# A change to a kernel

A Trainium2 kernel in raw Bass. Each change is traced through the code before it is run; then its result is given, and at the end why.

## The inputs

From the reference program:

~~~python
D_MODEL = 1024
BATCH = 1
SEQ = 256
DEPTH = 2
HEAD_DIM = 64
ATT_HEADS = D_MODEL // HEAD_DIM
ATT_WIDTH = ATT_HEADS * HEAD_DIM
ROT_DIM = HEAD_DIM // 4
ROPE_THETA = 500000.0
DILATED_PATTERNS = ((128, 1), (512, 4), (2048, 16))
MAX_REACH = 2048
Q_BLOCK = 128
SSM_WIDTH = D_MODEL // 2
SSM_GROUP = 16
SSM_GROUPS = SSM_WIDTH // SSM_GROUP
SSM_STATE = 64
POOL_WIDTH = 2 * D_MODEL
POOL_WINDOWS = (2, 4, 8, 16)
POOL_GROUP = POOL_WIDTH // len(POOL_WINDOWS)
EVEN_IN = 4 * ATT_WIDTH + 2 * SSM_WIDTH
EVEN_OUT = ATT_WIDTH + SSM_WIDTH
ODD_IN = 2 * POOL_WIDTH
N_EVEN = (DEPTH + 1) // 2
N_ODD = DEPTH // 2
RMS_EPS = 1e-6
RET_HEAD_DIM = 128
RET_WIDTH = D_MODEL // 2
RET_HEADS = RET_WIDTH // RET_HEAD_DIM
HGRN_HEAD_DIM = 128
HGRN_WIDTH = D_MODEL - RET_WIDTH
HGRN_HEADS = HGRN_WIDTH // HGRN_HEAD_DIM
MIX_WIDTH = RET_WIDTH + HGRN_WIDTH
IN_WIDTHS = [RET_WIDTH] * 4 + [HGRN_WIDTH] * 5
IN_COLS = sum(IN_WIDTHS)
RET_CHUNK = 128
HGRN_CHUNK = 64
ROPE_BASE = 10000.0
def setup_inputs(seed=0):
    out = dict(first_inputs(seed))
    for name, value in second_inputs(seed + 1).items():
        if name != "x":
            out[name + "_2"] = value
    return out
def setup_inputs(seed=0):
    import zlib
    import numpy as np
    out = dict(_drawn_inputs(seed))
    spreads = {}
    factors = {'ssm_a_re': 8.0,
     'ssm_glu_b': 5.917,
     'norm1_g_2': 2.822,
     'ret_norm_g_2': 6.363,
     'hgrn_norm_g_2': 6.573,
     'lower_bounds_2': 8.0,
     'norm2_g_2': 4.292,
     'final_norm_g_2': 2.832}
    for name, (base, spread) in spreads.items():
        noise = np.random.default_rng([zlib.crc32(name.encode()), seed]).standard_normal(out[name].shape)
        drawn = base * np.exp(spread * noise) if base else spread * noise
        out[name] = __import__('jax').numpy.asarray(drawn.astype(out[name].dtype))
    for name, factor in factors.items():
        out[name] = (out[name] * factor).astype(out[name].dtype)
    return out
~~~

## The kernel

This version passes the check below. Parts that the changes do not touch are left out, as marked.

~~~python
# ... lines 1 to 5 stand in the diff
F32 = mybir.dt.float32
F32R = mybir.dt.float32r
U8 = mybir.dt.uint8
ALU = mybir.AluOpType
ACT = mybir.ActivationFunctionType
X = mybir.AxisListType.X
P = 128
S = 256
D = 1024
NT = S // P
DC = D // P
HEADS, HD = 16, 64
ROT = HD // 4
SSM_W, SSM_G, SSM_H, SSM_N = 512, 32, 16, 64
SSM_TILES = SSM_G * SSM_N // P
SL = 4
SB = S // SL
WINDOWS = (2, 4, 8, 16)
POOL_W = 2048
RH, RD = 4, 128
LEVELS = 8
NE, CAP, FF = 16, 32, 1024
EPS = 1e-6
RING = 6
EXTRA, EXTRA_AT = 4, 3584
# ... lines 31 to 59 left out
def constants():
    con = np.zeros((P, NCON), np.float32)
    put = lambda name, a: con.__setitem__((slice(None), slice(*CON[name])), np.asarray(a, np.float32).reshape(P, -1))
# ... lines 63 to 65 left out
    mult = (d <= 128).astype(float) + ((d % 4 == 0) & (d <= 512)) + ((d % 16 == 0) & (d <= 2048))
# ... lines 67 to 80 left out
    put("quarter", np.full((P, 1), 0.25))
    put("round", np.full((P, 1), ROUND))
    put("unround", np.full((P, 1), -ROUND))
# ... lines 84 to 106 left out
        self.eng, self.sem, self.n = eng, sem, 0
# ... lines 108 to 115 left out
def build(nc, a, out):
    with ExitStack() as ctx:
        def sb(name, shape, dt=F32):
            return ctx.enter_context(nc.sbuf_tensor(name, shape, dt))
        def sem(name):
            return ctx.enter_context(nc.semaphore(name))
        WORK = 17920
        BOARD = WORK + DC * S
        shared = [("ring", [P, RING, SLOT]), ("xs", [P, NT, D]), ("board", [P, BOARD])]
        with ExitStack() as names:
            ring, xs, board = [names.enter_context(nc.sbuf_tensor(n, shape, F32)) for n, shape in shared]
# ... lines 127 to 130 left out
        row = sb("row", [P, D])
# ... lines 132 to 135 left out
        rstd = sb("rstd", [P, NT])
        DP = [ctx.enter_context(nc.psum_tensor(f"dense{i}", [P, 2, 512], F32)) for i in range(2)]
        WB = [ctx.enter_context(nc.psum_tensor(f"bank{i}", [P, 512], F32)) for i in range(4)]
        def vc(name, c=None):
            lo, hi = VEC[name]
            return vec[:, lo:hi] if c is None else vec[:, lo + c:lo + c + 1]
# ... lines 142 to 171 left out
        bmat = xs[:, 0, :].rearrange("p (t f m) -> p t f m", f=2, t=SSM_TILES)
        cmat = xs[:, 1, :].rearrange("p (f t m) -> p f t m", f=2, t=SSM_TILES)
        within = [xs[:, 1, P * t:P * t + P] for t in range(8)] + [area(16896 + P * t, "p (n) -> p n", n=P) for t in range(8)]
# ... lines 175 to 178 left out
        by_im = row[:].rearrange("p (f t m) -> p f t m", f=2, t=SSM_TILES)
        steps = row[:].rearrange("p (t b) -> p t b", t=SSM_TILES)
# ... lines 181 to 190 left out
        attT = xs[:].rearrange("p i (c s) -> p (i c) s", s=S)
# ... lines 192 to 221 left out
        kdiag = xs[:, 0, :].rearrange("p (h s) -> p h s", h=RH)
        kmix = [xs[:, 0, :], xs[:, 1, :]]
# ... lines 224 to 227 left out
        mix = xs
# ... lines 229 to 231 left out
        at = [0]
# ... lines 233 to 244 left out
        wselT = next_area("p (i s) -> p i s", i=NT, s=P)
# ... lines 246 to 248 left out
        ye = next_area("p (n) -> p n", n=256)
# ... lines 250 to 264 left out
        def by_columns(w, rows, lo, n):
            return w[0:rows, lo:lo + n].rearrange("(k p) n -> p k n", p=P), rows // P, n
# ... lines 267 to 269 left out
        for lo in (4096, 0, 512, 1024, 1536, 2048, 2560, 4608, None, 3072, 3584):
            units.append(by_columns(a["ssm_glu_w"][0], SSM_W, 0, 512) if lo is None else by_columns(wi, D, lo, 512))
# ... lines 272 to 290 left out
        landed = [sem(f"landed{i}") for i in range(RING + EXTRA)]
# ... lines 292 to 297 left out
        for u in range(len(units)):
            extra = [extra_slot(u - m) for m in MOE if 0 <= u - m < 6 * NE and extra_slot(u - m) is not None]
# ... lines 300 to 304 left out
        SWITCH = place[LAST_X + 1]
        def ring_slot(t):
            turn = (t - SWITCH) % RING
            return t % (RING - 1) if t < SWITCH else RING - 1 if turn == RING - 1 else (SWITCH + turn) % (RING - 1)
# ... lines 309 to 325 left out
        def slot_mem(s):
            return ring[:, s, :] if s < RING else board[:, EXTRA_AT + (s - RING) * SLOT:EXTRA_AT + (s - RING + 1) * SLOT]
# ... lines 328 to 345 left out
        x_ready = sem("x_ready")
# ... lines 347 to 354 left out
        full_ready = sem("full_ready")
# ... lines 356 to 396 left out
        out_sent = sem("out_sent")
# ... lines 398 to 421 left out
        lg_exp = sem("lg_exp")
        aff_sb = sem("aff_sb")
        aff_ps = sem("aff_ps")
        slot_sb = sem("slot_sb")
        slot_ps = sem("slot_ps")
        sel_ready = sem("sel_ready")
        zero_set = sem("zero_set")
        csel_sb = sem("csel_sb")
        wsel_sb = sem("wsel_sb")
        gt_ps = sem("gt_ps")
        ge_ps = sem("ge_ps")
        ge_sb = sem("ge_sb")
        xe_ps = sem("xe_ps")
        xe_sb = sem("xe_sb")
        gt_sb = sem("gt_sb")
        sg_sb = sem("sg_sb")
        hid_sb = sem("hid_sb")
        ht_ps = sem("ht_ps")
        ht_sb = sem("ht_sb")
# ... lines 441 to 446 stand in the diff
        PICKED = range(1, LEVELS - 2)
        PLAIN = [0, LEVELS - 2, LEVELS - 1, LEVELS]
        LP = 2 * len(PLAIN)
        block = ctx.enter_context(nc.Block())
        @block.sync
        def _(sp):
            sp.dma_start(vec[:], a["vectors"]).then_inc(vec_in, 16)
            for i in range(NT):
                sp.dma_start(x[:, i, :], a["x"][0][i * P:(i + 1) * P, :]).then_inc(x_in[i], 16)
            sp.dma_start(con[:], a["constants"]).then_inc(small_in, 16)
            def load(u):
                src, k, n = units[u]
                if free_at(place[u]):
                    sp.wait_ge(unit_done, free_at(place[u]))
                sp.dma_start(slot_of(u), src).then_inc(landed[slot_no[u]], 16)
            for u in range(FIRST2[0]):
                load(u)
            for l in range(2):
                for u in range(FIRST2[l], OUT2[l]):
                    load(u)
                halves = [a[n][l].rearrange("e (p k) n -> e p k n", k=DC) for n in ("w_gate_2", "w_up_2")]
                down = a["w_down_2"][l].rearrange("e (q p b) n -> e p q b n", p=P, b=2)
                def load_moe(e, j, turn=None):
                    u = MOE[l] + j
                    s = slot_no[u]
                    if turn is not None:
                        sp.wait_ge(unit_done, turn * (6 * TURN_E) + (u - WHEEL + 1))
                    elif j > ONCE:
                        sp.wait_ge(unit_done, u - (WHEEL if j - ONCE > WHEEL else WHEEL + 1) + 1)
                    elif s >= RING:
                        if s == RING:
                            sp.wait_ge(gm_sb, 4 * (l + 1))
                        sp.wait_ge(*((unit_done, OUT2[l] + 1), (rp_ps, RH * (l + 1)), (ho_ps, l + 1), (lg_ps, l + 1))[s - RING])
                    else:
                        sp.wait_ge(unit_done, free_at(place[u]))
                    j = j % 6
# ... lines 483 to 488 stand in the diff
                        dst = slot_mem(s).rearrange("p (q n) -> p q n", q=2)
                    sp.dma_start(dst, src).then_inc(landed[s], 16)
                load_moe(0, 2)
                for u in range(OUT2[l], MOE[l]):
                    load(u)
                load_moe(0, 3)
                for j in range(6 * (HEAD_E + TURN_E)):
                    if j not in (2, 3):
                        load_moe(j // 6, j)
                with sp.Fori(1, TURNS) as turn:
                    for j in range(6 * HEAD_E, 6 * (HEAD_E + TURN_E)):
                        load_moe(turn * TURN_E + j // 6, j, turn)
# ... lines 501 to 509 stand in the diff
            g = nc.gpsimd
            gp.wait_ge(x_in[0], 16)
            gp.dma_start(b_rows, a["ssm_b"].rearrange("p (c f n) -> p c f n", c=4, f=2)).then_inc(bmat_in, 16)
            lo, hi = VEC["ssm_d"]
            for i in range(SL):
                gp.dma_start(skip[32 * i:32 * i + 32, :].rearrange("p (j c) -> p j c", j=4),
                             a["vectors"][:, lo:hi].rearrange("(j m) c -> m j c", j=4)).then_inc(skip_in, 16)
            gp.wait_ge(xt_ps, 4)
            gp.dma_start(cmat, a["ssm_c"].rearrange("p (f t m) -> p f t m", f=2, t=SSM_TILES)).then_inc(cmat_in, 16)
            for w, t in enumerate((q_tok, k_tok)):
                gp.wait_ge(dense_out, 3 + 2 * w)
                hv = t.rearrange("p i (h c) -> p i h c", c=HD)
                for i in range(NT):
                    x1, x2 = hv[:, i, :, 0:8], hv[:, i, :, 8:16]
                    cc = cn("rope_c").rearrange("p (i c) -> p i c", i=NT)[:, i:i + 1, :].to_broadcast([P, HEADS, 8])
                    ss = cn("rope_s").rearrange("p (i c) -> p i c", i=NT)[:, i:i + 1, :].to_broadcast([P, HEADS, 8])
                    t4 = [rtmp[:, n * P:(n + 1) * P].rearrange("p (h c) -> p h c", c=8) for n in range(4)]
                    own.go(g.tensor_tensor(t4[0], x1, cc, ALU.mult))
                    own.go(g.tensor_tensor(t4[1], x2, ss, ALU.mult))
# ... lines 529 to 534 left out
            gp.dma_start(row[:], a["post_norm"][0:1, :].partition_broadcast(P)).then_inc(row_in, 16)
# ... lines 536 to 540 left out
            gp.dma_start(row[:], a["post_norm"][1:2, :].partition_broadcast(P)).then_inc(row_in, 16)
            gp.wait_ge(x_ready, 4)
            n_rot = 0
            for l in range(2):
                for w, t in enumerate((rq_tok, rk_tok)):
                    gp.wait_ge(dense_out, 26 + 11 * l + (1, 8)[w])
                    hv = t.rearrange("p i (h c) -> p i h c", c=RD)
                    for i in range(NT):
# ... lines 549 to 551 left out
                        t4 = [row[:, n * 256:(n + 1) * 256].rearrange("p (h c) -> p h c", c=64) for n in range(4)]
# ... lines 553 to 569 left out
            gp.dma_start(row[:], a["final_norm_g_2"].rearrange("(o n) -> o n", o=1).partition_broadcast(P)).then_inc(row_in, 16)
        @block.scalar
        def _(act):
# ... lines 573 to 576 left out
            def rms(i, src):
                own.link(s.activation(xs[:, i, :], src, ACT.Square, accum_out=ssq[:, i:i + 1]))
# ... lines 579 to 591 left out
            def rms_halves(i, of, first, second):
                act.wait_ge(*first)
                own.link(s.activation(xs[:, i, 0:512], of[:, 0, :], ACT.Square, accum_out=stat[:, 7, 0:1]))
                own.go(s.activation(stat[:, 7, 1:2], stat[:, 7, 0:1], ACT.Identity, scale=1.0 / D, bias=eps[:]))
                act.wait_ge(*second)
                own.link(s.activation(xs[:, i, 512:1024], of[:, 1, :], ACT.Square, accum_out=ssq[:, i:i + 1]))
                s.activation(std[:, i:i + 1], ssq[:, i:i + 1], ACT.Sqrt, scale=1.0 / D, bias=stat[:, 7, 1:2]).then_inc(std_ready, 1)
            def gain_high(i, at):
                for half in range(2):
                    c = slice(4 * half, 4 * half + 4)
                    act.wait_ge(gained, 2 * (at + i) + half + 1)
                    s.activation(xT_r[:, c, i * P:(i + 1) * P], xs[:].rearrange("p i (c s) -> p c i s", c=DC)[:, c, i, :],
                                 ACT.Copy).then_inc(gain_hi, 1)
            def tok_out(u, dst, lo, scale=1.0, d=None):
                act.wait_ge(unit_done, u + 1)
                s.activation(dst[:, :, lo:lo + 512], DP[u % 2 if d is None else d][:], ACT.Copy, scale=scale).then_inc(dense_out, 1)
            def t_out(u, dst, c0, func=ACT.Copy, d=None):
                act.wait_ge(unit_done, u + 1)
                s.activation(dst[:, c0:c0 + 4, :], DP[u % 2 if d is None else d][:].rearrange("p b (c s) -> p (b c) s", c=2),
# ... lines 611 to 662 left out
            def high_part(u):
                act.wait_ge(landed[slot_no[u]], 16 * count_in[u])
# ... lines 665 to 695 left out
            for b in range(8):
                act.wait_ge(qk_ps, b + 1)
                dst = (qT if b < 4 else kT)[:, 2 * (b % 4):2 * (b % 4) + 2, :]
                s.activation(dst, WB[b % 4][:].rearrange("p (c s) -> p c s", c=2), ACT.Copy).then_inc(qk_sb, 1)
# ... lines 700 to 735 left out
            for g, more in enumerate(((24, 25), (26,), (27,), ())):
                for u in more:
# ... lines 738 to 747 left out
            for l in range(2):
# ... lines 749 to 768 left out
                def plain(n):
# ... lines 770 to 772 left out
                    for tl in range(NT):
                        src = WB[2 * (n % 2) + tl][:].rearrange("p (h t) -> p h t", h=RH)
                        if n in (0, LEVELS):
                            s.activation((cross if n else pairs)[:, tl], src, ACT.Copy).then_inc(lv_plain, 1)
                            continue
                        half = 1 << (n - 1)
                        for at in range(0, P, half):
                            rows, other = slice(at, at + half), slice(at ^ half, (at ^ half) + half)
                            ins = s.activation(pairs[rows, tl, :, other], src[rows, :, other], ACT.Copy)
# ... lines 782 to 826 left out
                for i in range(NT):
                    s.activation(affe[:, i, :], WB[0][:, NE * i:NE * i + NE], ACT.Exp, scale=rstd[:, i:i + 1],
                                 bias=stat[:, 5, i:i + 1], accum_out=stat[:, 6, i:i + 1]).then_inc(lg_exp, 1)
                with act.Fori(0, NE) as e:
# ... lines 831 to 833 left out
                    s.activation(wselT, WB[1][:, 256:512].rearrange("p (i s) -> p i s", i=NT), ACT.Copy).then_inc(gt_sb, 1)
# ... lines 835 to 841 left out
        def _(dve):
            own = Chain(dve, dve_own)
            v = nc.vector
            tt, ts, stt = v.tensor_tensor, v.tensor_scalar, v.scalar_tensor_tensor
            v.memset(eps[:], EPS).then_inc(eps_set, 1)
            count = {"std": 0, "xt": 0, "hi": 0}
            def inverse(i):
                count["std"] += 1
                dve.wait_ge(std_ready, count["std"])
                own.link(v.reciprocal(rstd[:, i:i + 1], std[:, i:i + 1]))
            def normalise(i):
                inverse(i)
                for b in range(2):
                    half = slice(512 * b, 512 * b + 512)
                    ts(xs[:, i, half], x[:, i, half], rstd[:, i:i + 1], None, ALU.mult).then_inc(xs_ready, 1)
            def gain_out(i, name, low=None):
                for half in range(2):
                    count["xt"] += 1
                    dve.wait_ge(xt_ps, count["xt"])
                    g = vc(name)[:, 4 * half:4 * half + 4].unsqueeze(2).to_broadcast([P, 4, P])
                    if low is not None:
                        c = slice(4 * half, 4 * half + 4)
                        tt(xs[:].rearrange("p i (c s) -> p c i s", c=DC)[:, c, i, :],
# ... lines 865 to 868 left out
                for half in range(2 if low is not None else 0):
                    count["hi"] += 1
                    dve.wait_ge(gain_hi, count["hi"])
                    c = slice(4 * half, 4 * half + 4)
                    tt(low[:, c, i, :], xs[:].rearrange("p i (c s) -> p c i s", c=DC)[:, c, i, :],
                       xT_r[:, c, i * P:(i + 1) * P].bitcast(F32), ALU.subtract).then_inc(xT_ready, 1)
            def norm_between(k, name):
                dve.wait_ge(row_in, 16 * k)
                for i in range(NT):
                    inverse(i)
                    for b in range(2):
                        half = slice(512 * b, 512 * b + 512)
                        ins = stt(xs[:, i, half], DP[i][:, b, :], rstd[:, i:i + 1], row[:, half], ALU.mult, ALU.mult)
# ... lines 882 to 886 left out
                        tt(x[:, i, half], x[:, i, half], xs[:, i, half], ALU.add).then_inc((sum_half, x_ready)[b], 1)
# ... lines 888 to 896 left out
            own.link(stt(sm(3), sm(3), 1.0, sm(1), ALU.add, ALU.mult))
# ... lines 898 to 902 left out
            own.link(stt(sm(12), sm(11), -6.28125, sm(7), ALU.mult, ALU.add))
            own.link(stt(sm(12), sm(11), -(2 * math.pi - 6.28125), sm(12), ALU.mult, ALU.add))
# ... lines 905 to 918 left out
            own.link(stt(sm(5), sm(6), 1.0, sm(5), ALU.add, ALU.mult))
# ... lines 920 to 956 left out
            own.link(stt(z[:, 1], by_im[:, 0], -1.0, by_re[:, 1], ALU.mult, ALU.subtract))
# ... lines 958 to 979 left out
            def states(c):
                here = slice(4 * SB * c, 4 * SB * (c + 1))
# ... lines 982 to 1004 left out
            def low_part(u, quarter=None):
                dve.wait_ge(hi_done, SPLIT.index(u) + 1)
                hi, lo = slot_of(u, True)
                if quarter is None:
                    tt(lo, slot_of(u), hi.bitcast(F32), ALU.subtract).then_inc(lo_done, 1)
                    return
                k = slice(units[u][1] * quarter // 4, units[u][1] * (quarter + 1) // 4)
# ... lines 1012 to 1018 left out
            for t in range(SSM_TILES):
                dve.wait_ge(within_ps, t // 4 + 1)
                stt(within[t], ident, skip[:, 4 * (t % 4) + t // 4:4 * (t % 4) + t // 4 + 1], WB[2 + t // 4 % 2][:, P * (t % 4):P * (t % 4) + P], ALU.mult,
# ... lines 1022 to 1035 left out
            def gated_heads(b):
                both = slice(2 * b, 2 * b + 2)
# ... lines 1038 to 1084 left out
            for g in range(4):
                low_part(16 + g)
                for b in range(2):
                    n = 2 * g + b
                    dve.wait_ge(mix_sb, n + 1)
                    c = slice(2 * n, 2 * n + 2)
# ... lines 1091 to 1094 left out
            for g, more in enumerate(((24, 25), (), (26,), ())):
                for u in more:
# ... lines 1097 to 1099 left out
                for c in range(4):
                    ins = stt(gT[:, 4 * g + c, :], d[:, c // 2, (c % 2) * S:(c % 2 + 1) * S], vc("pscale", 4 * g + c),
                              gT[:, 4 * g + c, :], ALU.mult, ALU.mult).then_inc(gated, 1)
                dve.wait_ge(g_hi_done, g + 1)
                c = slice(4 * g, 4 * g + 4)
# ... lines 1105 to 1110 left out
            for l in range(2):
# ... lines 1112 to 1129 left out
                def pick(n):
                    dve.wait_ge(lv_ps, 9 * l + n + 1)
                    for tl in range(NT):
                        src = WB[2 * (n % 2) + tl][:].rearrange("p (h t) -> p h t", h=RH)
                        m = masks[:, n:n + 1, :].to_broadcast([P, RH, P])
                        v.copy_predicated(pairs[:, tl], m, src).then_inc(lv_sb, 1)
# ... lines 1136 to 1182 left out
                def merge(k):
                    gain, gate = ((f"ret_{l}", rgT), (f"hgrn_{l}", hgT))[k]
                    for b in range(2):
                        dve.wait_ge(gm_ps, 4 * l + 2 * (1 - k) + b + 1)
                        both = slice(4 * k + 2 * b, 4 * k + 2 * b + 2)
                        for c in range(2):
                            own.go(stt(mT[:, 4 * k + 2 * b + c, :], WB[2 * (1 - k) + b][:, c * S:(c + 1) * S],
# ... lines 1190 to 1203 left out
                def add_half(i, b):
                    half = slice(512 * b, 512 * b + 512)
# ... lines 1206 to 1220 left out
                stt(stat[:, 5, 0:2], stat[:, 4, 0:2], -1.0, rstd[:], ALU.mult, ALU.mult).then_inc(lg_max, 1)
# ... lines 1222 to 1224 left out
                ts(xs[:, 1, :], x[:, 1, :], rstd[:, 1:2], None, ALU.mult).then_inc(xs_ready, 2)
# ... lines 1226 to 1250 left out
                def expert_out(e):
                    dve.wait_ge(unit_done, e * 6 + (MOE[l] + 6))
                    v.tensor_copy(ye, WB[3][:, 0:256]).then_inc(ye_sb, 1)
                def choose(e):
                    dve.wait_ge(wsel_sb, e * 2 + 2 * NE * l)
                    tt(csel, slot[:, :, bass.ds(e, 1)].to_broadcast([P, NT, CAP]),
                       cn("slots").unsqueeze(1).to_broadcast([P, NT, CAP]), ALU.is_equal).then_inc(csel_sb, 1)
                dve.wait_ge(sel_ready, l + 1)
                chosen_rows(0)
                expert_input(0)
                choose(1)
                with dve.Fori(0, NE - 2) as e:
                    hidden(e)
                    chosen_rows(e + 1)
                    expert_out(e)
                    expert_input(e + 1)
                    choose(e + 2)
                hidden(NE - 2)
                chosen_rows(NE - 1)
                expert_out(NE - 2)
# ... lines 1271 to 1279 stand in the diff
                if l == 0:
                    rows_of = lambda c, i: xs[:].rearrange("p i (c s) -> p c i s", c=DC)[:, c, i, :]
                    for i in range(NT):
                        dve.wait_ge(x_ready, 8 + 2 * i)
                        normalise(i)
                        for half in range(2):
                            count["xt"] += 1
                            dve.wait_ge(xt_ps, count["xt"])
                            c = slice(4 * half, 4 * half + 4)
                            tt(rows_of(c, i), WB[2 * i + half][:].rearrange("p (c s) -> p c s", c=4),
                               vc("n1_1")[:, c].unsqueeze(2).to_broadcast([P, 4, P]), ALU.mult).then_inc(full_ready, 1)
                    dve.wait_ge(full_ready, 4)
                    for i in range(NT):
                        for half in range(2):
                            c = slice(4 * half, 4 * half + 4)
                            hi = xT_r[:, c, i * P:(i + 1) * P]
                            own.link(v.tensor_copy(hi, rows_of(c, i)))
                            tt(x_lo2[:, c, i, :], rows_of(c, i), hi.bitcast(F32), ALU.subtract).then_inc(xT_ready, 1)
                else:
                    dve.wait_ge(x_ready, 16)
# ... lines 1300 to 1306 stand in the diff
            def arrived(u):
                if u in SPLIT:
                    pe.wait_ge(lo_done, vector_lows(u))
                else:
                    pe.wait_ge(landed[slot_no[u]], 16 * count_in[u])
            def ahead(slots, n):
                if n < len(slots):
                    for step in slots[n]:
                        step()
            def products(o, x_parts, y_parts, start, stop):
                mm(o, x_parts[0], y_parts[0], start=start, stop=False)
                mm(o, x_parts[0], y_parts[1], start=False, stop=False)
                return mm(o, x_parts[1], y_parts[0], start=False, stop=stop)
            def token_unit(u, act_T, d, slots=()):
                w = slot_of(u, u in SPLIT)
                nk = units[u][1]
                arrived(u)
                for i in range(NT):
                    for k in range(nk):
                        if k % (nk // 2) == 0:
# ... lines 1327 to 1330 left out
                        else:
                            last = mm(d[:, i, :], act_T[:, k, i, :], w[:, k, :], start=k == 0, stop=k == nk - 1)
                last.then_inc(unit_done, 1)
            def t_unit(u, act_T, d, slots=()):
# ... lines 1335 to 1337 left out
                for c in range(4):
                    ahead(slots, c)
                    for k in range(nk):
# ... lines 1341 to 1346 left out
                        last = mm(d[:, c // 2, (c % 2) * S:(c % 2 + 1) * S], w[:, k, c * P:(c + 1) * P],
                                  act_T[:, k, :], start=k == 0, stop=k == nk - 1)
                last.then_inc(unit_done, 1)
            def rows_unit(u, act_T, first, last_unit, slots=(), late=(), tiles=(0, 1)):
                w = slot_of(u, u in SPLIT)
                arrived(u)
                for at, i in enumerate(tiles):
                    for n in range(2):
                        ahead(slots, 2 * at + n)
                        for k in range(4):
# ... lines 1357 to 1363 left out
                            last = mm(DP[i][:, n, :], act_T[k][:, i * P:(i + 1) * P], w[:, k, 512 * n:512 * n + 512],
# ... lines 1365 to 1370 left out
            count = {"xs": 0, "xT": 0, "full": 0}
            def transpose_x(i):
                transpose_rows(xs, i)
            def transpose_rows(rows, i):
                for half in range(2):
                    if rows is xs:
                        count["xs"] += 1
                        pe.wait_ge(xs_ready, count["xs"])
                    for c in range(4):
                        last = tr(WB[2 * i + half][:, c * P:(c + 1) * P],
                                  rows[:, i, (4 * half + c) * P:(4 * half + c + 1) * P], ident)
                    last.then_inc(xt_ps, 1)
            def tile_in_xT():
                count["xT"] += 2
                pe.wait_ge(xT_ready, count["xT"])
# ... lines 1386 to 1388 left out
            tile_in_xT()
            tile_in_xT()
# ... lines 1391 to 1398 left out
            def blocks(_):
                pe.wait_ge(dense_out, 1)
                pe.wait_ge(bmat_sb, 2)
                for c in range(4):
                    for i in range(SL):
                        for j in range(4):
                            r = slice(32 * j, 32 * j + 32)
                            last = mm(WB[j][32 * i:32 * i + 32, SB * c:SB * c + SB], ident[r, r],
# ... lines 1407 to 1418 left out
            def within_blocks(c):
# ... lines 1420 to 1425 left out
                for t in tiles_of(c):
                    o = WB[2 + c % 2][:, P * (t % 4):P * (t % 4) + P]
                    for i in range(1, SL):
                        mm(o[32 * i:32 * i + 32, 0:32 * i], bmat[:, t, 0, :], cn("none")[:, 0:32 * i], start=True, stop=True)
                    for f in range(2):
                        for i in range(SL):
                            last = mm(o[32 * i:32 * i + 32, 32 * i:P], bmat[:, t, f, :], cpow[f][:, t, 0:P - 32 * i],
                                      start=f == 0, stop=f == 1, skip_group_check=True)
                last.then_inc(within_ps, 1)
            def drives(c):
# ... lines 1436 to 1439 left out
                for f in range(2):
                    for t in tiles_of(c):
                        last = mm(WB[c % 2][:, (4 * f + t % 4) * SB:(4 * f + t % 4 + 1) * SB], bpow[f][:, t, :],
                                  u_blocks[:, t, :], start=True, stop=True)
                last.then_inc(drive_ps, 1)
            def outputs(c):
# ... lines 1446 to 1451 left out
                for t in tiles_of(c):
                    o, at = WB[2 + c % 2][:, SB * (t % 4):SB * (t % 4) + SB], SB * (t % 4)
                    mm(o, within[t], u_blocks[:, t, :], start=True, stop=False, skip_group_check=True)
                    for f in range(2):
                        last = mm(o[:, 1:SB], cpow[f][:, t, :], state[c % 2][:, f, at:at + SB - 1], start=False, stop=f == 1,
                                  skip_group_check=True)
                last.then_inc(y_ps, 1)
            def by_token(_):
                pe.wait_ge(yb_sb, 4)
                pe.wait_ge(drive_used, 4)
                for c in range(4):
                    for j in range(4):
                        for i in range(SL):
                            t, r = 4 * c + j, slice(32 * i, 32 * i + 32)
                            last = mm(WB[i][32 * j:32 * j + 32, SB * c:SB * c + SB], ident[r, r], y_blocks[r, t, :],
# ... lines 1467 to 1469 left out
            def qk_transposes(b):
                src = q_tok if b < 4 else k_tok
# ... lines 1472 to 1476 left out
                for c in range(2):
                    for i in range(NT):
                        ch = 2 * (b % 4) + c
                        last = tr(WB[b % 4][:, (2 * c + i) * P:(2 * c + i + 1) * P], src[:, i, ch * P:(ch + 1) * P], ident)
                last.then_inc(qk_ps, 1)
            def scores(n):
# ... lines 1483 to 1486 left out
                for q, cols, keys in ((slice(0, P), slice(0, P), slice(0, P)), (slice(P, S), slice(P, 3 * P), slice(0, S))):
                    for h in range(2):
                        r = slice(64 * h, 64 * h + 64)
                        last = mm(WB[h][:, cols], qT[r, n, q], kT[r, n, keys], start=True, stop=True)
                last.then_inc(sc_ps, 1)
            def turned(n):
# ... lines 1493 to 1496 left out
                for h in range(2):
                    for k in range(3):
                        last = mm(WB[2 + h][:, k * P:(k + 1) * P], esc[:, h, k, :], scale[:, h, (k + 1) // 2, :], start=True,
                                  stop=True)
                last.then_inc(et_ps, 1)
            def values(n):
                pe.wait_ge(et_sb, 2 * n + 2)
                for i, j, k, start, stop in ((0, 0, 0, True, True), (1, 0, 1, True, False), (1, 1, 2, False, True)):
                    for h in range(2):
                        r, at = slice(64 * h, 64 * h + 64), (2 * n + h) * HD
                        last = mm(WB[2 + i][r, 3 * P:4 * P], v_tok[:, j, at:at + HD], escT[:, h, k, :], start=start, stop=stop,
                                  skip_group_check=True)
# ... lines 1509 to 1512 left out
            def at(step, n):
                return lambda: step(n)
# ... lines 1515 to 1517 left out
            for m in range(1, 11):
# ... lines 1519 to 1527 left out
                elif m == 7:
# ... lines 1529 to 1542 left out
            tile_in_xT()
            pe.wait_ge(pool_in, 16)
            def pooled(g):
                pe.wait_ge(dense_out, 16 + g + 1)
                for b in range(2):
# ... lines 1548 to 1550 left out
                    for c in range(2):
                        ch = 4 * g + 2 * b + c
                        o = WB[n % 4][:, c * S:(c + 1) * S]
                        mm(o, u_tok[:, 0, ch * P:(ch + 1) * P], poolm[:, g, 0:S], start=True, stop=False)
                        last = mm(o[:, P:S], u_tok[:, 1, ch * P:(ch + 1) * P], poolm[:, g, S:3 * P], start=False,
                                  stop=True)
                    last.then_inc(mix_ps, 1)
            for g in range(4):
# ... lines 1559 to 1562 left out
                token_unit(14 + g, (xT_r, x_lo), DP[g % 2], [[], [at(pooled, g - 1)], [], []] if g else
                           [[], [at(transpose_x, 1)], [tile_in_xT], []])
            for g in range(4):
                pe.wait_ge(dense_out, 16 + 4 + g - 1)
                t_unit(18 + g, (xT_r, x_lo), DP[g % 2], [[], [at(pooled, 3)], [], []] if g == 0 else ())
            for g in range(4):
                if g < 2:
                    pe.wait_ge(dense_out, 16 + 8 - 1 + g)
                else:
                    pe.wait_ge(gated, 4 * (g - 1))
                pe.wait_ge(mix_lo_done, 2 * g + 2)
                c = slice(4 * g, 4 * g + 4)
                t_unit(22 + g, (mix_hi[:, c, :], mix_lo[:, c, :].rearrange("p c (i s) -> p c i s", i=NT)), DP[g % 2])
            pe.wait_ge(gated, 12)
            for n in range(4):
                pe.wait_ge(g_lo_done, n + 1)
                rows_unit(26 + n, [[t[:, 4 * n + c, :] for c in range(4)] for t in (g_hi, g_lo)], n == 0, n == 3,
                          [[], [], [lambda: pe.wait_ge(gated, 16)], []] if n == 0 else ())
            for l in range(2):
                u, DO = FIRST2[l], 26 + 11 * l
# ... lines 1583 to 1590 stand in the diff
                        pe.wait_ge(km_ready, (LEVELS - 1) * l + n)
                    if n >= 2 and n - 2 in PLAIN:
                        pe.wait_ge(lv_plain, LP * l + 2 * (PLAIN.index(n - 2) + 1))
                    elif n >= 2:
                        pe.wait_ge(lv_sb, 2 * (len(PICKED) * l + n - 2))
                    for tl in range(NT):
                        for h in range(RH):
                            o = WB[2 * (n % 2) + tl][:, h * P:(h + 1) * P]
                            here = h * S + tl * P
                            if n == 0:
                                x_, y_ = kdiag[:, h, tl * P:(tl + 1) * P], qs[:, h, tl * P:(tl + 1) * P]
                            elif n == LEVELS:
                                t = 1 - tl
                                x_, y_ = k2[:, tl, h, tl * P:(tl + 1) * P], q2[:, t, h * S + t * P:h * S + (t + 1) * P]
                            else:
                                half = 1 << (n - 1)
                                x_ = kmix[n % 2][:, here:here + P]
                                y_ = bass.AP(tensor=q2.tensor, offset=Q2_AT + here, ap=[
                                    [BOARD, P], [2 * half, P // (2 * half)], [RH * S + half, 2], [1, half]])
                                o = o.rearrange("p (m r n) -> p m r n", r=2, n=half)
                            last = mm(o, x_, y_, start=True, stop=True)
                    last.then_inc(lv_ps, 1)
                def hgrn_out():
                    pe.wait_ge(lv_plain, LP * (l + 1))
                    for j in range(NT):
                        for h in range(RH):
                            o, c = WB[2 + j][:, h * P:(h + 1) * P], slice(h * P, (h + 1) * P)
                            mm(o, pairs[:, j, h, :], v2_tok[:, j, c], start=True, stop=False)
                            last = mm(o, cross[:, 1 - j, h, :], v2_tok[:, 1 - j, c], start=False, stop=True)
# ... lines 1620 to 1629 left out
                def ret_scores(h):
# ... lines 1631 to 1634 left out
                    for i in range(NT):
                        last = mm(WB[h % 2][:, i * S:(i + 1) * S], rkT[:, h, i * P:(i + 1) * P], rqT[:, h, :],
                                  start=True, stop=True)
                    last.then_inc(rs_ps, 1)
                def ret_out(h):
# ... lines 1640 to 1643 left out
                    for j in range(NT):
                        for i in range(NT):
                            last = mm(WB[2 + j][:, h * P:(h + 1) * P], rsc[h % 2][:, i, j * P:(j + 1) * P],
# ... lines 1647 to 1661 left out
                        last = tr(WB[2 * i + half][:, c * P:(c + 1) * P], x[:, i, (4 * half + c) * P:(4 * half + c + 1) * P], ident)
                    last.then_inc(xt_ps, 1)
                def first_rows():
                    for half in range(2):
                        rows_half(0, half)
                def logits(i, half):
                    count["xT"] += 1
                    pe.wait_ge(xT_ready, count["xT"])
                    for k in range(4 * half, 4 * half + 4):
                        last = mm(WB[0][:, NE * i:NE * i + NE], xT[:, k, i * P:(i + 1) * P], wr[:, l, k, :], start=k == 0,
                                  stop=k == DC - 1)
                    return last
                def first_logits():
                    for half in range(2):
                        logits(0, half)
                    rows_half(1, 0)
                read_out = (1, 2, 4, 6, 7, 8, 9, 10, 11)
                ahead_of = {4: [[], [], [at(level, 0)], [at(level, 1)]],
                            5: [[at(level, 2)], [at(level, 3)], [at(level, 4)], [at(level, 5)]],
                            6: [[at(level, 6)], [at(level, 7)], [at(level, 8)], [hgrn_out]],
# ... lines 1682 to 1688 stand in the diff
                    if n == 1 and l == 1:
                        tile_in_xT()
                        tile_in_xT()
                    if n >= 2:
                        pe.wait_ge(dense_out, DO + read_out[n - 2])
                    if u + n in WHOLE:
                        token_unit(u + n, xs[:].rearrange("p i (c s) -> p c i s", c=DC), DP[n % 2], ahead_of.get(n, ()))
                        continue
                    (token_unit if n in (0, 4, 5, 6) else t_unit)(u + n, (xT_r, x_lo2), DP[n % 2], ahead_of.get(n, ()))
                def bank_read():
                    pe.wait_ge(dense_out, DO + 11)
                pe.wait_ge(dense_out, DO + 10)
                pe.wait_ge(router_in, 32)
                for n in range(2):
                    pe.wait_ge(gm_sb, 4 * l + 2 * (n + 1))
                    chunks = range(4 - 4 * n, 8 - 4 * n)
                    rows_unit(OUT2[l] + n, [[t[:, c, :] for c in chunks] for t in (m_hi, m_lo)], n == 0, n == 1,
                              [[], [], [bank_read, at(mix_transposes, 0)], []] if n == 0 else [[], [], [], [first_rows]],
                              [[], [], [], [first_logits]] if n else (), (0, 1) if n else (1, 0))
                rows_half(1, 1)
# ... lines 1709 to 1711 left out
                yb = [DP[r // 2][:, r % 2, :] for r in range(4)]
                def zero(rounds):
                    for _ in range(rounds):
                        for r in range(4):
                            last = mm(yb[r], zeros[:, 0:P], zeros, start=True, stop=True)
# ... lines 1717 to 1727 left out
                count["xs"] += 2 * NT
                def gather(e):
                    if isinstance(e, int) and e == 0:
                        pe.wait_ge(xs_ready, count["xs"])
                    pe.wait_ge(csel_sb, e + (NE * l + 1))
                    for i in range(NT):
                        for q in range(4):
                            last = mm(WB[3][32 * q:32 * q + 32, 256:512].rearrange("p (b m) -> p b m", b=2), csel[:, i, :],
                                      xs[:, i, :].rearrange("p (m q b) -> p q b m", q=4, b=2)[:, q], start=i == 0,
                                      stop=i == 1, skip_group_check=True)
# ... lines 1738 to 1743 left out
                def expert(e, j0, turn=None, more=True):
                    one = e + (NE * l + 1)
                    def in_place(j):
                        s = slot_no[MOE[l] + j0 + j]
                        had = 16 * count_in[MOE[l] + j0 + j]
                        pe.wait_ge(landed[s], had if turn is None else turn * (16 * (6 * TURN_E // WHEEL)) + had)
                        return slot_mem(s)
                    pe.wait_ge(xe_sb, one)
                    for j in range(4):
                        w = in_place(j)
                        for k in range(4):
                            for q in range(4):
                                last = mm(WB[0][32 * q:32 * q + 32, 256 * (j % 2):256 * (j % 2) + 256],
                                          xeT[:, 4 * (j // 2) + k, :], w[:, k * D + 256 * q:k * D + 256 * q + 256],
                                          start=j == 0 and k == 0, stop=j >= 2 and k == 3, skip_group_check=True)
                        last.then_inc(unit_done, 1)
                    if more:
                        gather(e + 1)
                    pe.wait_ge(wsel_sb, e * 2 + (2 * NE * l + 2))
                    for i in range(NT):
                        last = tr(WB[1][:, 256 + i * P:256 + (i + 1) * P], wsel[:, i].rearrange("p q c -> p (q c)"), ident)
                    last.then_inc(gt_ps, 1)
                    pe.wait_ge(hid_sb, one)
                    for b in range(2):
                        last = tr(WB[2][:, b * P:(b + 1) * P], hid[:, :, b], ident)
                    last.then_inc(ht_ps, 1)
                    pe.wait_ge(ht_sb, one)
                    if more:
                        pe.wait_ge(ge_sb, one + 1)
                    for j in range(2):
                        w = in_place(4 + j)
# ... lines 1775 to 1780 stand in the diff
                                              w[:, at:at + 256], start=q == 0 and b == 0, stop=q == 3 and b == 1,
                                              skip_group_check=True)
                        last.then_inc(unit_done, 1)
                    pe.wait_ge(gt_sb, one)
# ... lines 1785 to 1795 stand in the diff
                for e in range(HEAD_E):
                    expert(e, 6 * e)
                with pe.Fori(0, TURNS) as turn:
                    for r in range(HEAD_E, HEAD_E + TURN_E):
                        expert(turn * TURN_E + r, 6 * r, turn)
                for e in range(HEAD_E + TURN_E * TURNS, NE):
                    expert(e, 6 * e, more=e + 1 < NE)
_WEIGHTS = ["x", "post_norm", "even_w_in", "ssm_glu_w", "even_w_out", "odd_w_in", "pool_w", "odd_w_out", "w_in_2",
            "w_out_2", "w_router_2", "w_gate_2", "w_up_2", "w_down_2", "final_norm_g_2"]
def layout(inputs):
    g = {k: np.asarray(v) for k, v in inputs.items()}
    cols = lambda v: v.reshape(-1, P).T
    states = lambda v: v.reshape(SSM_TILES, P).T
    n2p = lambda v: v.reshape(P, DC)
    parts = {"pre0": cols(g["pre_norm"][0]), "pre1": cols(g["pre_norm"][1]),
             "pscale": cols(g["pool_scale"][0]), "glu_b": cols(g["ssm_glu_b"][0]), "ssm_d": cols(g["ssm_d"][0]),
             "lb0": cols(g["lower_bounds_2"][0]), "lb1": cols(g["lower_bounds_2"][1]),
             "a_re": states(g["ssm_a_re"][0]), "a_im": states(g["ssm_a_im"][0]),
             "log_dt": states(np.repeat(g["ssm_log_dt"][0], SSM_N))}
    for l in range(2):
# ... lines 1816 to 1834 left out
def kernel(**inputs):
    import concourse.bacc as _bacc
    from concourse.bass_utils import run_bass_kernel_spmd as _run
# ... lines 1838 to 1846 left out
~~~

## The check

Each version is built for the chip and then run in the instruction-level simulator with its race detector on. The run must end, and the outputs must be finite and agree with the reference within bounds. A version can fail by a data race, a semaphore race, a deadlock, NaN or inf, wrong values, a read of memory that it has not written, or a refusal by the build. The simulator fills memory that was never written with NaN and refuses most reads of bytes that still belong to an earlier tile. The race detector takes semaphore waits and drains, with what follows from them, as order. Queue order serves between TensorE's matmuls and transposes, except in the row-tile case below; on another engine it does not order a compute instruction's write after an earlier compute instruction's read, whatever the distance. It also counts as data races, when nothing orders them, two engines on one PSUM bank and 32-partition quadrant, reads included; two matmuls from different row tiles of one tiling mode into one bank and quadrant; and two Pool instructions in which different Q7 cores both read or both write the same 16 partitions, the cores being counted from each operand's start partition. A wait on an engine's compute instruction covers its earlier compute instructions. Most reads of SBUF or PSUM bytes last written under another tensor's name are refused, padding included.

## Change 1, to the kernel above

~~~diff
--- before.py
+++ after.py
@@ -1,5 +1,6 @@
 from contextlib import ExitStack
 import math
+from itertools import product
 import numpy as np
 import concourse.bass as bass
 from concourse import mybir
@@ -441,6 +442,8 @@
         ye_sb = sem("ye_sb")
         sc_y = sem("sc_y")
         final_done = sem("final_done")
+        tail_in = [sem(f"tail_in{n}") for n in range(3)]
+        sc_first = sem("sc_first")
         mix_ps = sem("mix_ps")
         mix_sb = sem("mix_sb")
         LV = 3 + 2 * (LEVELS - 1)
@@ -483,6 +486,12 @@
                     if j < 4:
                         src = halves[j % 2][bass.ds(e, 1), :, 4 * (j // 2):4 * (j // 2) + 4, :]
                         src, dst = src.rearrange("o p k n -> (o p) k n"), slot_mem(s).rearrange("p (k n) -> p k n", k=4)
+                    elif turn is None and e == NE - 1 and j == 5:
+                        for n in range(4):
+                            src = down[e, :, 2 + n // 2, n % 2, :]
+                            dst = slot_mem(s)[:, n * FF:(n + 1) * FF]
+                            sp.dma_start(dst, src).then_inc(tail_in[n - 1] if n else landed[s], 16)
+                        return
                     else:
                         src = down[bass.ds(e, 1), :, 2 * (j - 4):2 * (j - 4) + 2, :, :]
                         src = src.rearrange("o p q b n -> (o p) q (b n)")
@@ -501,9 +510,11 @@
                 for j in range(6 * (HEAD_E + TURN_E * TURNS), 6 * NE):
                     load_moe(j // 6, j)
             for i in range(NT):
-                sp.wait_ge(final_done, i + 1)
-                sp.dma_start(out[i * P:(i + 1) * P, :], xs[:, i, :]).then_inc(out_sent, 16)
-            sp.wait_ge(out_sent, 16 * NT)
+                for b in range(2):
+                    half = slice(512 * b, 512 * b + 512)
+                    sp.wait_ge(final_done, 2 * i + b + 1)
+                    sp.dma_start(out[i * P:(i + 1) * P, half], xs[:, i, half]).then_inc(out_sent, 16)
+            sp.wait_ge(out_sent, 16 * 2 * NT)
         @block.gpsimd
         def _(gp):
             own = Chain(gp, pool_own)
@@ -1271,9 +1282,9 @@
                 expert_input(NE - 1)
                 hidden(NE - 1)
                 expert_out(NE - 1)
-                dve.wait_ge(sc_y, NE * (l + 1))
                 for i in range(NT):
                     for b in range(2):
+                        dve.wait_ge(*((sc_y, NE * (l + 1)) if i + b else (sc_first, l + 1)))
                         tt(x[:, i, 512 * b:512 * b + 512].rearrange("p (r n) -> p r n", r=2),
                            x[:, i, 512 * b:512 * b + 512].rearrange("p (r n) -> p r n", r=2),
                            DP[b][:, :, 256 * i:256 * i + 256], ALU.add).then_inc(x_ready, 1)
@@ -1300,7 +1311,10 @@
             dve.wait_ge(row_in, 48)
             for i in range(NT):
                 inverse(i)
-                stt(xs[:, i, :], x[:, i, :], rstd[:, i:i + 1], row[:], ALU.mult, ALU.mult).then_inc(final_done, 1)
+                for b in range(2):
+                    half = slice(512 * b, 512 * b + 512)
+                    stt(xs[:, i, half], x[:, i, half], rstd[:, i:i + 1], row[:, half], ALU.mult,
+                        ALU.mult).then_inc(final_done, 1)
         @block.tensor
         def _(pe):
             mm, tr = nc.tensor.matmul, nc.tensor.transpose
@@ -1583,8 +1597,12 @@
                 def full_rows():
                     count["full"] += 2
                     pe.wait_ge(full_ready, count["full"])
+                def full_half():
+                    count["full"] += 1
+                    pe.wait_ge(full_ready, count["full"])
                 transpose_x(0)
-                (full_rows if l else tile_in_xT)()
+                if l == 0:
+                    tile_in_xT()
                 def level(n):
                     pe.wait_ge(lv_ready, LV * l + (2 * n + 1 if n >= 2 else 3))
                     if 1 <= n < LEVELS:
@@ -1682,7 +1700,8 @@
                             7: [[at(ret_transposes, 0)], [at(ret_transposes, 1)], [at(ret_scores, 0)], [at(ret_scores, 1)]],
                             8: [[at(ret_out, 0), at(ret_scores, 2)], [at(ret_out, 1), at(ret_scores, 3)],
                                 [at(ret_out, 2)], [at(ret_out, 3), at(mix_transposes, 1)]]}
-                ahead_of[0] = [[], [at(transpose_x, 1)], [full_rows if l else tile_in_xT], []]
+                ahead_of[0] = [[full_half], [full_half, at(transpose_x, 1)], [full_rows], []] if l else [
+                    [], [at(transpose_x, 1)], [tile_in_xT], []]
                 for n in range(9):
                     if n == 1 and l == 0:
                         pe.wait_ge(dense_out, DO)
@@ -1775,6 +1794,8 @@
                         for qq in range(2):
                             for b in range(2):
                                 q = 2 * j + qq
+                                if not more and j == 1 and qq + b > 0:
+                                    pe.wait_ge(tail_in[2 * qq + b - 1], 16 * (l + 1))
                                 for r in range(4):
                                     at = qq * 2 * FF + b * FF + 256 * r
                                     last = mm(WB[3][32 * r:32 * r + 32, 0:256], hidT[:, b, 32 * q:32 * q + 32],
@@ -1785,11 +1806,12 @@
                     if more:
                         gathered(e + 1)
                     pe.wait_ge(ye_sb, one)
-                    for i in range(NT):
-                        for r in range(4):
-                            rows = slice(32 * r, 32 * r + 32)
-                            last = mm(yb[r][:, 256 * i:256 * i + 256], wselT[rows, i, :], ye[rows, :], start=False,
-                                      stop=False, skip_group_check=True)
+                    for i, r in product(range(NT), range(4)) if more else ((i, r) for r, i in product(range(4), range(NT))):
+                        rows = slice(32 * r, 32 * r + 32)
+                        last = mm(yb[r][:, 256 * i:256 * i + 256], wselT[rows, i, :], ye[rows, :], start=False,
+                                  stop=False, skip_group_check=True)
+                        if not more and (i, r) == (1, 1):
+                            last.then_inc(sc_first, 1)
                     last.then_inc(sc_y, 1)
                 gather(0)
                 gathered(0)
~~~

### Trace

1. Hunks in order.
- Import of `product`.
- New semaphores `tail_in[0..2]` and `sc_first`.
- `load_moe`: unit 5 of expert 15 becomes four DMAs into one slot. The first increments `landed[s]`, the others `tail_in[0..2]`.
- Output: four half-row DMAs of `xs`, waiting `final_done` 1..4, with `out_sent` waited to 64.
- DVE expert add: the first add waits `sc_first`, the other three `sc_y`.
- DVE final norm: two `stt` per token tile.
- PE, layer 1: `full_rows` after `transpose_x(0)` is dropped, and `full_half` enters slots 0 and 1 of unit 0.
- PE, last expert: waits on `tail_in`, combine loop reordered, `sc_first` incremented at (i, r) = (1, 1).

2. Does the quarter DMA carry the right bytes? `down` has axes e, p, q, b, n with q = 1024/(128·2) = 4. For n = 0..3, `down[e, :, 2 + n // 2, n % 2, :]` takes (q, b) = (2,0), (2,1), (3,0), (3,1), each [128, 1024]. The old source for j = 5 was q = 2..3 in (q, b, n) order, at offsets 0, 1024, 2048, 3072. The destination `slot_mem(s)[:, n * FF:(n + 1) * FF]` gives the same offsets, for a ring slot or a board slot alike. The reader uses `at = qq * 2 * FF + b * FF + 256 * r`, so its chunk number is 2qq + b = n. Layout agrees.

3. Does each chunk have its wait? `in_place(5)` waits `landed[s]`, which still receives 16 for this unit, so `count_in` holds. Chunk 0 needs nothing more. For (qq, b) = (0,1), (1,0), (1,1) the wait is on `tail_in[0]`, `[1]`, `[2]` at 16·(l+1), before the r loop that reads the chunk. Each semaphore gets one DMA per layer: 16, then 32. The two conditions match: the loader splits on `turn is None and e == NE - 1 and j == 5` (after `j = j % 6`), and the reader on `not more and j == 1`, where `more=e + 1 < NE` is false only for e = 15. The loader's dynamic call passes `turn`, so the symbolic `e` is never compared.

4. Could the slot be reloaded, or `tail_in` raised, before the reader is through? A reload waits for `unit_done`, whose increment sits on the last matmul of the unit, after all three tail waits on the PE queue. Layer 1's tail DMAs stand behind further `unit_done` waits of layer 1. Among the DMAs that the change touches, the only semaphore shared by two in flight is `out_sent`, waited at its full total of 64. The Trainium skill, on DMA completion, warns about intermediate thresholds on a shared semaphore, and none is used.

5. Reordered combine. With `more` true the order is i outer, r inner, as before. For e = 15 the generator unpacks (r, i) from `product(range(4), range(NT))` and yields (i, r): (0,0), (1,0), (0,1), (1,1), (0,2), (1,2), (0,3), (1,3). `sc_first` is put on the fourth matmul and `sc_y` on the eighth. They are different instructions, so none carries both. Every (i, r) pair occurs once and accumulates with `start=False`, so the sum is unchanged.

6. Row tiles: rows 32r..32r+31 choose row tile r and `yb[r] = DP[r // 2][:, r % 2, :]` is a bank of its own. Consecutive matmuls now hit one bank from one row tile; no two row tiles meet in a bank. The neighbours before them are `WB[2]` and `WB[3]` work.

7. Can the first DVE add read `DP[0]` too early, or collide? For i = b = 0 it reads `DP[0][:, :, 0:256]`, the banks of yb[0] and yb[1]. All four matmuls into those banks (r = 0, 1; i = 0, 1) are at or before the one carrying `sc_first`. The TensorE page says matmuls start and complete in program order, and the checker counts a wait as covering earlier instructions. The remaining four write yb[2] and yb[3], i.e. `DP[1]`. Different banks, so no PSUM conflict. The next add has i + b = 1 and waits `sc_y` at 16(l+1), before touching `DP[1]`. The third, on `DP[0]` columns 256:512, waits it too. `sc_first` counts 1 then 2, matching `l + 1`.

8. Does the early add meet another user of `x`? It writes `x[:, 0, 0:512]`. The PE's `x` transposes, `rows_half`, and ScalarE's `rms` reads for this norm ran before the experts, and `normalise`-like reads were DVE's own, covered by the wait on `sc_first`: `gather(0)` waits `xs_ready` on the PE before it. `x_ready` still gets four increments in the same order, so waits of 8 + 2i and 16 keep their meaning.

9. Layer 1 entry. DVE, for i = 0, writes `rows_of(c, 0)` for chunks 0..3 then 4..7, incrementing `full_ready` each time, and the same for i = 1. The loop `for i`, `for k` with `k % (nk // 2) == 0` opens slots at k = 0 and k = 4 for nk = 8. The exact call of `ahead` is left out; the old list put the tile-1 wait at slot 2, which fits i = 1, k = 0. Slot 0 waits 1, covering `xs` chunks 0..3 of tile 0, read at k = 0..3. Slot 1 waits 2, covering chunks 4..7, then transposes tile 1. Slot 2 waits 4, covering tile 1. The unit reads `xs` directly under the `WHOLE` branch; `tile_in_xT` twice at n = 1 shows the split copies are first needed there.

10. Did the removed `full_rows` protect something else? Between `transpose_x(0)` and the loop stand only definitions. The first new write is `DP[0][:, 0, :]`. DVE's four adds reading DP precede `normalise(0)`, and `transpose_x(0)` already waits `xs_ready` from that; so they are covered. While PE streams the first half into `DP[0]`, DVE may read `WB[1]` and write `xs[:, 0, 512:1024]`, disjoint from PE's `xs[:, 0, 0:512]`. `transpose_x(1)` writes `WB[2]` and `WB[3]`, whose DVE reads come only after its own `xt_ps`. In-place overwriting of `xs` row 0 half 0 follows `xt_ps` of that half; half 1's transposes read other bytes. A cycle? DVE's tile-1 work after `normalise(1)` needs `transpose_x(1)`, which needs `full_ready` 2, produced from tile 0, and `xs_ready` from `normalise(1)`, which DVE runs before it waits for that transpose. No cycle.

11. Final norm. Each `inverse(i)` precedes two `stt` that read `rstd`, `row[:, half]` and `x[:, i, half]` and write `xs[:, i, half]`, incrementing `final_done` to 2i + b + 1. SP waits that same number and reads exactly that half while DVE writes another one. All operands are SBUF fp32, the tensors of equal width 512 and `rstd[:, i:i + 1]` one value per partition, legal for VectorE.

12. Resources: four semaphores are added. The full list is partly left out, but the printed line range suggests a total under the 256 on the core, of which some are reserved. No memory grows.

13. Weighing. No place led to a fault. The riskiest new access is DVE's add on `DP[0]` while PE still accumulates; it is closed by `if not more and (i, r) == (1, 1)`, with r outer so only `DP[1]` remains. The second is the half-wise read of `xs` in layer 1, closed by `[full_half], [full_half, at(transpose_x, 1)]`. What remains is the unseen slot call and semaphore total. The forecast is that the version passes.

Verdict before the run: it passes the check (chance of passing: 90 in 100).

### Result

The version passed the check. It also gave the right result on a Trainium2 chip.

## Why change 1 passed

A near version failed with a data race:

~~~text
PsumBankConflict: PSUM bank conflict (core 0): DVE READ(dense0) and the earlier PE WRITE(dense0) both use PSUM bank 0, partitions 0-31, and nothing orders them: the earlier instruction is PE instruction #5209 and engine DVE is only synchronized with PE instructions through #5208.
Prior Instruction I-7268 :  PE Matmult out=[dt.float32@dense0_set+256:[[1024, 128], [1, 256]]] in=[dt.float32@board_set+1856:[[19968, 32], [1, 256]], dt.float32@board_set+960:[[19968, 32], [1, 128]]] start_tensor_calc=False stop_tensor_calc=False tile_size=(32, 128) tile_position=(0, 0) 
[cut]
~~~

From that version to this one:

~~~diff
--- before.py
+++ after.py
@@ -1,4 +1,5 @@
 from contextlib import ExitStack
 import math
+from itertools import product
 import numpy as np
 import concourse.bass as bass
@@ -1283,6 +1284,6 @@
                 expert_out(NE - 1)
                 for i in range(NT):
-                    dve.wait_ge(*((sc_y, NE * (l + 1)) if i else (sc_first, l + 1)))
                     for b in range(2):
+                        dve.wait_ge(*((sc_y, NE * (l + 1)) if i + b else (sc_first, l + 1)))
                         tt(x[:, i, 512 * b:512 * b + 512].rearrange("p (r n) -> p r n", r=2),
                            x[:, i, 512 * b:512 * b + 512].rearrange("p (r n) -> p r n", r=2),
@@ -1806,10 +1807,9 @@
                         gathered(e + 1)
                     pe.wait_ge(ye_sb, one)
-                    for i in range(NT):
-                        for r in range(4):
-                            rows = slice(32 * r, 32 * r + 32)
-                            last = mm(yb[r][:, 256 * i:256 * i + 256], wselT[rows, i, :], ye[rows, :], start=False,
-                                      stop=False, skip_group_check=True)
-                        if not more and i == 0:
+                    for i, r in product(range(NT), range(4)) if more else ((i, r) for r, i in product(range(4), range(NT))):
+                        rows = slice(32 * r, 32 * r + 32)
+                        last = mm(yb[r][:, 256 * i:256 * i + 256], wselT[rows, i, :], ye[rows, :], start=False,
+                                  stop=False, skip_group_check=True)
+                        if not more and (i, r) == (1, 1):
                             last.then_inc(sc_first, 1)
                     last.then_inc(sc_y, 1)
~~~

The most fragile place is the early add on `DP[0]`, released by `sc_first` while the PE still has combine matmuls of the last expert to run. With `yb = [DP[r // 2][:, r % 2, :] for r in range(4)]`, r = 0 and 1 are the two banks of `DP[0]`, and each bank holds both i halves (columns 0:256 and 256:512).

The near version kept i outermost and raised `sc_first` after i = 0. The DVE then read `DP[0][:, :, 0:256]` while the matmuls of i = 1 were still to write the same banks. The message names that pair: a PE write at `dense0_set+256`, `tile_position=(0, 0)`, which is i = 1, r = 0, and a DVE read in PSUM bank 0. PE #5209 is the first matmul past the covered #5208. Disjoint columns do not help. The rule, stated in the check and on the PSUM skill page, goes by bank and 32-partition quadrant.

Here the last expert runs r outermost, and `if not more and (i, r) == (1, 1)` marks the fourth of eight matmuls, the last one into `DP[0]`. The other four write `DP[1]`. Since `DP[1]` is unfinished then, the i = 0, b = 1 add must wait longer, and `if i + b` sends it to `sc_y`.

The trace in hindsight. The forecast was right, and for the real cause. Step 7 decided it, with the order listed in step 5: four matmuls, (0,0), (1,0), (0,1), (1,1) as (i, r), fill `DP[0]` before `sc_first`, and the remaining four touch only `DP[1]`. Step 9 rested on the left-out call of `ahead` in `token_unit` and on the contents of `WHOLE`. Step 10 leaned on that placement and on left-out lines, and step 12 guessed the semaphore total. The pass settles in the simulator that these hold: the half-wise waits cause no race or cycle, and the build accepts four more semaphores. The chip's right result is separate evidence for the values.

To carry over. When a reader is released before an accumulation loop ends, list the matmuls still to come by PSUM bank and quadrant, not by column, and check that each reader released early touches only banks already finished.
